# A change to a kernel

A Trainium2 kernel in Tile for eight cores. Each change is traced through the code before it is run; then its result is given, and at the end why.

## The inputs

From the reference program:

~~~python
D_MODEL = 1024
BATCH = 1
SEQ = 2048
DEPTH = 1
N_META = 16
MIX_WIDTH = 2 * D_MODEL
DN_HEAD_DIM = 128
DN_WIDTH = D_MODEL
DN_HEADS = DN_WIDTH // DN_HEAD_DIM
DN_CONV = 4
CHUNK = 64
SC_WIDTH = MIX_WIDTH - DN_WIDTH
SC_CONV = 3
EPS = 1e-6
SPLITS = (
    3 * DN_WIDTH,
    4 * DN_WIDTH,
    4 * DN_WIDTH + DN_HEADS,
    4 * DN_WIDTH + 2 * DN_HEADS,
    4 * DN_WIDTH + 2 * DN_HEADS + SC_WIDTH,
    4 * DN_WIDTH + 2 * DN_HEADS + 2 * SC_WIDTH,
    4 * DN_WIDTH + 2 * DN_HEADS + 3 * SC_WIDTH,
)
IN_COLS = 4 * DN_WIDTH + 2 * DN_HEADS + 4 * SC_WIDTH
kernel_name = "hymba_gdn_shortconv_hybrid"
_drawn_inputs = setup_float32
def setup_float32(seed: int = 0) -> dict:
    key = jax.random.key(0)
    ks = jax.random.split(key, 12)
    x = jax.random.normal(ks[0], (BATCH, SEQ, D_MODEL), jnp.float32)
    meta_tokens = jax.random.normal(ks[1], (N_META, D_MODEL), jnp.float32)
    norm_g = 1.0 + 0.02 * jax.random.normal(ks[2], (DEPTH, D_MODEL), jnp.float32)
    w_in = jax.random.normal(ks[3], (DEPTH, D_MODEL, IN_COLS), jnp.float32) * (D_MODEL ** -0.5)
    dn_conv_w = jax.random.normal(ks[4], (DEPTH, DN_CONV, 3 * DN_WIDTH), jnp.float32) * (DN_CONV ** -0.5)
    dn_A_log = jnp.log(jax.random.uniform(ks[5], (DEPTH, DN_HEADS), jnp.float32, 1.0, 16.0))
    dt = jnp.exp(jax.random.uniform(ks[6], (DEPTH, DN_HEADS), jnp.float32, np.log(1e-3), np.log(1e-1)))
    dn_dt_bias = dt + jnp.log(-jnp.expm1(-dt))
    dn_out_g = 1.0 + 0.02 * jax.random.normal(ks[7], (DEPTH, DN_HEAD_DIM), jnp.float32)
    sc_conv_w = jax.random.normal(ks[8], (DEPTH, SC_CONV, SC_WIDTH), jnp.float32) * (SC_CONV ** -0.5)
    w_out = jax.random.normal(ks[9], (DEPTH, MIX_WIDTH, D_MODEL), jnp.float32) * (MIX_WIDTH ** -0.5)
    final_g = 1.0 + 0.02 * jax.random.normal(ks[10], (D_MODEL,), jnp.float32)
    return {"x": x, "meta_tokens": meta_tokens, "norm_g": norm_g, "w_in": w_in,
            "dn_conv_w": dn_conv_w, "dn_A_log": dn_A_log, "dn_dt_bias": dn_dt_bias,
            "dn_out_g": dn_out_g, "sc_conv_w": sc_conv_w, "w_out": w_out, "final_g": final_g}
def setup_float32(seed=0):
    import zlib
    import numpy as np
    out = dict(_drawn_inputs(seed))
    spreads = {}
    factors = {'meta_tokens': 3.271, 'norm_g': 2.956, 'dn_out_g': 7.781, 'final_g': 2.921}
    for name, (base, spread) in spreads.items():
        noise = np.random.default_rng([zlib.crc32(name.encode()), seed]).standard_normal(out[name].shape)
        drawn = base * np.exp(spread * noise) if base else spread * noise
        out[name] = __import__('jax').numpy.asarray(drawn.astype(out[name].dtype))
    for name, factor in factors.items():
        out[name] = (out[name] * factor).astype(out[name].dtype)
    return out
def setup_inputs():
    return {k: jnp.asarray(v).astype(jnp.bfloat16) for k, v in setup_float32(0).items()}
~~~

## The kernel

This version passes the check below.

~~~python
import numpy as np
import ml_dtypes
import concourse.bass as bass
from concourse import mybir
BF = mybir.dt.bfloat16
F32 = mybir.dt.float32
ALU = mybir.AluOpType
ACTF = mybir.ActivationFunctionType
GROUP = [list(range(8))]
D = 1024
NM = 16
NT = 17
POS = NT * 128
EPS = 1e-6
LEVELS = (2, 4, 8, 16, 32, 64)
NEG = -1e30
def input_shard_spec():
    return {}
def _consts():
    i = np.arange(128)
    ident = np.eye(128, dtype=np.float32)
    cum = (i[:, None] <= i[None, :]).astype(np.float32)
    strict = np.where(i[None, :] > i[:, None], 0.0, NEG).astype(np.float32)
    incl = np.where(i[None, :] >= i[:, None], 0.0, NEG).astype(np.float32)
    m1t = ((i[None, :] == i[:, None] + 1) & (i[:, None] % 2 == 0)).astype(np.float32)
    lev = []
    for b in LEVELS:
        even = np.array([c for c in range(128) if (c // b) % 2 == 0])
        lev.append((i[:, None] // b == even[None, :] // b + 1).astype(np.float32))
    bf = np.concatenate([ident, strict, incl, m1t] + lev, axis=1)
    return bf.astype(ml_dtypes.bfloat16), cum
def kernel(tc, ins, outs):
    nc = tc.nc
    out = outs[0]
    V, S, P, T = nc.vector, nc.scalar, nc.gpsimd, nc.tensor
    x, w_in, w_out = ins["x"], ins["w_in"], ins["w_out"]
    pid = nc.partition_id()
    cbf, cf32 = _consts()
    cbf_d = nc.inline_tensor(cbf, name="cbf")
    cf32_d = nc.inline_tensor(cf32, name="cf32")
    def after(inst, dep):
        tc.add_manual_dep(inst.ins, dep.ins.name,
                          mybir.DependencyInfo(mybir.DependencyClass.Sync, mybir.DependencyReason.DATA), reason="order")
    with (
        tc.sbuf_pool(name="big", bufs=1) as big,
        tc.sbuf_pool(name="work", bufs=2) as work,
        tc.psum_pool(name="ps", bufs=1) as ps,
    ):
        xo = big.tile([128, 2, D], BF, name="xo")
        for i in range(2):
            nc.sync.dma_start(out=xo[:, i, :], in_=x[0, bass.ds(pid * 128 + i * 1024, 128), :])
        C = big.tile([128, cbf.shape[1]], BF, name="C")
        nc.scalar.dma_start(out=C[:], in_=cbf_d[:, :])
        pr = big.tile([24, 128], BF, name="pr")
        nc.scalar.dma_start(out=pr[0:8, :], in_=ins["norm_g"][0].rearrange("(k p) -> k p", p=128))
        xm = big.tile([NM, D], BF, name="xm")
        nc.scalar.dma_start(out=xm[:], in_=ins["meta_tokens"][:, :])
        ident = C[:, 0:128]
        strict = C[:, 128:256]
        incl = C[:, 256:384]
        m1t = C[:, 384:512]
        levm = {b: C[:, 512 + 64 * n:576 + 64 * n] for n, b in enumerate(LEVELS)}
        cw = ins["dn_conv_w"]
        for j in range(4):
            nc.sync.dma_start(
                out=pr[8 + 3 * j:11 + 3 * j, :],
                in_=cw[0, j].rearrange("(s c) -> s c", s=3)[:, bass.ds(pid * 128, 128)],
            )
        nc.sync.dma_start(out=pr[20:23, :], in_=ins["sc_conv_w"][0, :, bass.ds(pid * 128, 128)])
        nc.sync.dma_start(out=pr[23:24, :], in_=ins["dn_out_g"][:, :])
        wv = w_in[0].rearrange("(k p) c -> p k c", p=128)
        wqkv = big.tile([128, 3, 8, 128], BF, name="wqkv", tag="wqkv")
        for s in range(3):
            nc.sync.dma_start(out=wqkv[:, s], in_=wv[:, :, bass.ds(pid * 128 + s * 1024, 128)])
        cum = big.tile([128, 128], F32, name="cum")
        nc.sync.dma_start(out=cum[:], in_=cf32_d[:, :])
        hd = big.tile([128, 2], BF, name="hd")
        nc.sync.dma_start(out=hd[:, 0:1], in_=ins["dn_A_log"][0:1, bass.ds(pid, 1)].to_broadcast([128, 1]))
        nc.sync.dma_start(out=hd[:, 1:2], in_=ins["dn_dt_bias"][0:1, bass.ds(pid, 1)].to_broadcast([128, 1]))
        onesf = big.tile([128, 128], F32, name="onesf")
        V.memset(onesf[:], 1.0)
        ones1 = big.tile([128, 1], BF, name="ones1")
        V.memset(ones1[:], 1.0)
        mhalf = big.tile([128, 4], F32, name="mhalf")
        V.memset(mhalf[:], -0.5)
        eb = big.tile([128, 1], F32, name="eb")
        V.memset(eb[:], EPS)
        hm = big.tile([128, 8, 128], BF, name="hm")
        V.memset(hm[:], 0.0)
        hmine = [big.tile([128, 8, 128], BF, name=f"hmine{i}") for i in range(2)]
        hx = [big.tile([128, 8, 8, 128], BF, name=f"hx{i}", tag=f"hx{i}") for i in range(2)]
        def rsq(a):
            p, n = a.shape
            P.tensor_scalar(a, a, EPS, None, ALU.add)
            P.tensor_tensor(a, a, mhalf[0:p, 0:n], ALU.pow)
        def scaled(src, n):
            sq = work.tile([128, D], BF, name="sq", bufs=1)
            ss = work.tile([128, 1], F32, name="ss")
            S.activation(sq[:n], src, ACTF.Square, scale=1.0 / 32, accum_out=ss[:n])
            rsq(ss[:n])
            xs = work.tile([128, D], BF, name="xs", tag="xs")
            V.tensor_scalar(xs[:n], src, ss[:n], None, ALU.mult)
            return xs
        def transp(xs, n, q):
            pt = ps.tile([128, 4, 128], F32, name="pt", tag="mm", bufs=2)
            for k in range(4):
                T.matmul(pt[:, k, 0:n], lhsT=xs[:n, (4 * q + k) * 128:(4 * q + k + 1) * 128],
                         rhs=ident[0:n, 0:n], start=True, stop=True)
            return pt
        xs0 = scaled(xo[:, 0, :], 128)
        pp = ps.tile([128, 24], F32, name="pp", tag="d", bufs=4)
        T.matmul(pp[:], lhsT=pr[:], rhs=ident[0:24, 0:24], start=True, stop=True)
        prT = big.tile([128, 24], F32, name="prT")
        V.tensor_copy(prT[:, 0:20], pp[:, 0:20])
        V.tensor_scalar(prT[:, 20:23], pp[:, 20:23], 0.5, None, ALU.mult)
        V.tensor_copy(prT[:, 23:24], pp[:, 23:24])
        dog = prT[:, 23:24]
        gT = prT[:, 0:8]
        bc = []
        with tc.collective(replica_groups=GROUP, shared_outs=[hx[0][:], hx[1][:]], sems=2) as cc:
            for i in range(2):
                xs = xs0 if i == 0 else scaled(xo[:, 1, :], 128)
                for q in range(2):
                    pt = transp(xs, 128, q)
                    V.tensor_tensor(hmine[i][:, 4 * q:4 * q + 4, :], pt[:],
                                    gT[:, 4 * q:4 * q + 4].unsqueeze(2).to_broadcast([128, 4, 128]), ALU.mult)
                cc.remote_dma_broadcast_einops(
                    hx[i][:].rearrange("p r k t -> p r (k t)"), hmine[i][:].rearrange("p k t -> p (k t)"),
                    remote_sem=cc.sems[i], repeat="R p c -> S p R c")
                bc.append(cc.last_trigger)
            for i in range(2):
                cc.wait_inc(cc.sems[i], 16, acquire=[hx[i][:]])
        xs = scaled(xm[:], NM)
        for q in range(2):
            pt = transp(xs, NM, q)
            V.tensor_tensor(hm[:, 4 * q:4 * q + 4, 112:128], pt[:, :, 0:NM],
                            gT[:, 4 * q:4 * q + 4].unsqueeze(2).to_broadcast([128, 4, NM]), ALU.mult)
        def late(o, i_):
            after(nc.sync.dma_start(out=o, in_=i_), bc[0])
        wz = big.tile([128, 8, 130], BF, name="wz")
        late(wz[:, :, 0:128], wv[:, :, bass.ds(pid * 128 + 3072, 128)])
        late(wz[:, :, 128:129], wv[:, :, bass.ds(pid + 4096, 1)])
        late(wz[:, :, 129:130], wv[:, :, bass.ds(pid + 4104, 1)])
        wsc = big.tile([128, 4, 8, 128], BF, name="wsc")
        for s in (1, 2, 0, 3):
            late(wsc[:, s], wv[:, :, bass.ds(pid * 128 + 4112 + s * 1024, 128)])
        wo = big.tile([128, 16, D], BF, name="wo")
        wov = w_out[0].rearrange("(k p) c -> p k c", p=128)
        for n in range(4):
            late(wo[:, 4 * n:4 * n + 4, :], wov[:, 4 * n:4 * n + 4, :])
        fg = big.tile([128, D], BF, name="fg")
        late(fg[:], ins["final_g"][:].unsqueeze(0).to_broadcast([128, D]))
        qk = big.tile([128, 2, POS], BF, name="qk")
        vT = big.tile([128, POS], BF, name="vT")
        P.memset(qk[:, :, 0:112], 0.0)
        P.memset(vT[:, 0:112], 0.0)
        pre = [big.tile([128, 3 + NM + 2048], BF, name=f"pre{s}", tag=f"pre{s}") for s in range(3)]
        for s in range(3):
            P.memset(pre[s][:, 0:3], 0.0)
        pss = ps.tile([128, 2, NT], F32, name="pss", tag="o", bufs=1)
        def proj(w, wi, dst_ps):
            for k in range(8):
                rhs = hm[:, k, 112:128] if wi == 0 else hx[(wi - 1) // 2][:, 4 * ((wi - 1) % 2):4 * ((wi - 1) % 2) + 4, k, :]
                T.matmul(dst_ps, lhsT=w[:, k, :], rhs=rhs, start=(k == 0), stop=(k == 7))
        def span(wi):
            return (0, NM) if wi == 0 else (NM + 512 * (wi - 1), 512)
        def qkv_window(wi):
            t0, n = span(wi)
            for s in (2, 1, 0):
                pm = ps.tile([128, 512], F32, name="pm", tag="mm", bufs=2)
                proj(wqkv[:, s], wi, pm[:, 0:n])
                S.copy(pre[s][:, 3 + t0:3 + t0 + n], pm[:, 0:n])
                cv = work.tile([128, 512], BF, name="cv")
                taps = [prT[:, 8 + 3 * j + s:9 + 3 * j + s] for j in range(4)]
                src = [pre[s][:, t0 + j:t0 + j + n] for j in range(4)]
                if s == 2:
                    P.tensor_scalar(cv[:, 0:n], src[0], taps[0], None, ALU.mult)
                    for j in range(1, 4):
                        tp = work.tile([128, 512], BF, name="tp")
                        P.tensor_scalar(tp[:, 0:n], src[j], taps[j], None, ALU.mult)
                        P.tensor_tensor(cv[:, 0:n], cv[:, 0:n], tp[:, 0:n], ALU.add)
                else:
                    V.tensor_scalar(cv[:, 0:n], src[0], taps[0], None, ALU.mult)
                    for j in range(1, 4):
                        V.scalar_tensor_tensor(cv[:, 0:n], src[j], taps[j], cv[:, 0:n], ALU.mult, ALU.add)
                dst = (qk[:, s, :] if s < 2 else vT[:])[:, 112 + t0:112 + t0 + n]
                S.activation(dst, cv[:, 0:n], ACTF.Silu)
            lo, hi = (0, 128) if wi == 0 else (112 + t0, 112 + t0 + n)
            sqk = work.tile([128, 2, 512], BF, name="sqk", bufs=1)
            V.tensor_tensor(sqk[:, :, 0:hi - lo], qk[:, :, lo:hi], qk[:, :, lo:hi], ALU.mult)
            for c in range(lo // 128, hi // 128):
                for s in range(2):
                    T.matmul(pss[:, s, c:c + 1], lhsT=sqk[:, s, c * 128 - lo:(c + 1) * 128 - lo], rhs=ones1[:],
                             start=True, stop=True)
        for wi in range(5):
            qkv_window(wi)
        zs = big.tile([128, NT, 128], BF, name="zs")
        ab = big.tile([128, 2, NT], F32, name="ab")
        for g0 in range(0, NT, 3):
            cs = list(range(g0, min(NT, g0 + 3)))
            pz = ps.tile([128, 3, 130], F32, name="pz", tag="mm", bufs=2)
            for n, c in enumerate(cs):
                w, cc_ = (c - 1) // 4, (c - 1) % 4
                for k in range(8):
                    l = hm[:, k, :] if c == 0 else hx[w // 2][:, 4 * (w % 2) + cc_, k, :]
                    T.matmul(pz[:, n, :], lhsT=l, rhs=wz[:, k, :], start=(k == 0), stop=(k == 7))
            m = len(cs)
            S.activation(zs[:, g0:g0 + m, :], pz[:, 0:m, 0:128], ACTF.Silu)
            V.tensor_copy(ab[:, :, g0:g0 + m].rearrange("p s c -> p c s"), pz[:, 0:m, 128:130])
        lnr = big.tile([128, 2, NT], F32, name="lnr")
        S.activation(lnr[:], pss[:], ACTF.Ln, bias=eb[:])
        V.tensor_scalar(lnr[:, 0, :], lnr[:, 0, :], -0.5, -0.5 * float(np.log(128.0)), ALU.mult, ALU.add)
        V.tensor_scalar(lnr[:, 1, :], lnr[:, 1, :], -0.5, None, ALU.mult)
        hdf = big.tile([128, 2], F32, name="hdf")
        V.tensor_copy(hdf[:], hd[:])
        na = big.tile([128, 1], F32, name="na")
        S.activation(na[:], hdf[:, 0:1], ACTF.Exp)
        V.tensor_scalar(na[:], na[:], -1.0, None, ALU.mult)
        V.tensor_scalar(ab[:, 0, :], ab[:, 0, :], hdf[:, 1:2], None, ALU.add)
        V.tensor_scalar(ab[:, 1, :], ab[:, 1, :], -1.0, None, ALU.mult)
        sp = big.tile([128, 2, NT], F32, name="sp")
        V.scalar_tensor_tensor(sp[:], ab[:], -1.0, ab[:], ALU.mult, ALU.min)
        S.activation(sp[:], sp[:], ACTF.Exp)
        S.activation(sp[:], sp[:], ACTF.Ln, bias=1.0)
        V.scalar_tensor_tensor(sp[:], ab[:], 0.0, sp[:], ALU.max, ALU.add)
        g = big.tile([128, NT], F32, name="g")
        V.tensor_scalar(g[:], sp[:, 0, :], na[:], None, ALU.mult)
        pg = ps.tile([128, 2, NT], F32, name="pg", tag="d", bufs=4)
        T.matmul(pg[:, 0, :], lhsT=cum[:], rhs=g[:], start=True, stop=True)
        T.matmul(pg[:, 1, :], lhsT=onesf[:], rhs=g[:], start=True, stop=True)
        G = big.tile([128, 2, NT], F32, name="G")
        V.tensor_copy(G[:], pg[:])
        Gc, Gt = G[:, 0, :], G[:, 1, :]
        b1 = big.tile([128, NT], F32, name="b1")
        V.tensor_tensor(b1[:], lnr[:, 1, :], Gc, ALU.subtract)
        e = big.tile([128, 2, NT], F32, name="e")
        V.tensor_tensor(e[:, 0, :], lnr[:, 0, :], Gc, ALU.add)
        V.tensor_tensor(e[:, 1, :], lnr[:, 1, :], Gc, ALU.add)
        V.tensor_tensor(e[:, 1, :], e[:, 1, :], sp[:, 1, :], ALU.subtract)
        ehl = big.tile([128, 2, 2, NT], BF, name="ehl")
        V.tensor_copy(ehl[:, 0], e[:])
        V.tensor_tensor(ehl[:, 1], e[:], ehl[:, 0], ALU.subtract)
        tmp = big.tile([128, NT], F32, name="tmp")
        V.tensor_tensor(tmp[:], Gt, b1[:], ALU.add)
        skd = big.tile([128, NT], F32, name="skd")
        S.activation(skd[:], tmp[:], ACTF.Exp)
        beta = big.tile([128, NT], F32, name="beta")
        S.activation(beta[:], sp[:, 1, :], ACTF.Exp, scale=-1.0)
        gl = big.tile([128, NT], F32, name="gl")
        S.activation(gl[:], Gt, ACTF.Exp)
        s2 = big.tile([128, NT], F32, name="s2")
        S.activation(s2[:], e[:, 1, :], ACTF.Exp)
        V.tensor_scalar(s2[:], s2[:], -1.0, None, ALU.mult)
        mixc = [big.tile([128, 8, 128], BF, name=f"mixc{i}") for i in range(2)]
        mixd = [big.tile([128, 8, 128], BF, name=f"mixd{i}") for i in range(2)]
        ch = big.tile([128, 2 + NM + 2048], BF, name="ch", tag="pre0")
        P.memset(ch[:, 0:2], 0.0)
        def sc_window(wi):
            t0, n = span(wi)
            pc = ps.tile([128, 512], F32, name="pc", tag="mm", bufs=2)
            proj(wsc[:, 1], wi, pc[:, 0:n])
            scc = work.tile([128, 512], BF, name="scc")
            S.copy(scc[:, 0:n], pc[:, 0:n])
            ph = ps.tile([128, 512], F32, name="ph", tag="mm", bufs=2)
            proj(wsc[:, 2], wi, ph[:, 0:n])
            V.tensor_tensor(ch[:, 2 + t0:2 + t0 + n], ph[:, 0:n], scc[:, 0:n], ALU.mult)
            if wi == 0:
                return
            y = work.tile([128, 512], BF, name="y", tag="cv")
            V.tensor_scalar(y[:], ch[:, t0:t0 + n], prT[:, 20:21], None, ALU.mult)
            for j in range(1, 3):
                V.scalar_tensor_tensor(y[:], ch[:, t0 + j:t0 + j + n], prT[:, 20 + j:21 + j], y[:], ALU.mult, ALU.add)
            pb = ps.tile([128, 512], F32, name="pb", tag="mm", bufs=2)
            proj(wsc[:, 0], wi, pb[:])
            yb = work.tile([128, 512], BF, name="yb")
            V.tensor_tensor(yb[:], pb[:], y[:], ALU.mult)
            pz = ps.tile([128, 512], F32, name="pzz", tag="mm", bufs=2)
            proj(wsc[:, 3], wi, pz[:])
            th = work.tile([128, 512], BF, name="th")
            S.activation(th[:], pz[:], ACTF.Tanh, scale=0.5)
            zz = work.tile([128, 512], BF, name="zz", tag="tp")
            V.scalar_tensor_tensor(zz[:], th[:], 1.0, pz[:], ALU.add, ALU.mult)
            w = wi - 1
            P.tensor_tensor(mixc[w // 2][:, 4 * (w % 2):4 * (w % 2) + 4, :], yb[:].rearrange("p (s t) -> p s t", t=128),
                            zz[:].rearrange("p (s t) -> p s t", t=128), ALU.mult)
        yfull = {}
        for b in LEVELS:
            for par in range(2):
                yt = big.tile([128, 4, 128], BF, name=f"yf{b}_{par}")
                P.memset(yt[:], 0.0)
                yfull[b, par] = yt
        Sf = big.tile([128, 128], F32, name="Sf")
        V.memset(Sf[:], 0.0)
        Sb = None
        def dp(shape, name):
            return ps.tile(shape, F32, name=name, tag="d", bufs=4)
        class Grp:
            pass
        def st_decay(G_):
            cs, n = G_.cs, G_.n
            p0, p1, W = cs[0] * 128, (cs[-1] + 1) * 128, n * 128
            pe2 = dp([128, 4, 128], "pe2")
            for m, c in enumerate(cs):
                for t in range(2):
                    T.matmul(pe2[:, m, :], lhsT=ehl[:, t, 0, c:c + 1].to_broadcast([128, 128]), rhs=ident,
                             start=(m == 0 and t == 0), stop=(t == 1), skip_group_check=True)
            F = work.tile([128, 512], BF, name="F")
            S.activation(F[:, 0:W], pe2[:, 0:n, :].rearrange("p c t -> p (c t)"), ACTF.Exp)
            G_.qd = qd = work.tile([128, 512], BF, name="qd")
            P.tensor_tensor(qd[:, 0:W], qk[:, 0, p0:p1], F[:, 0:W], ALU.mult)
            T.matmul(pe2[:, 0:n, :], lhsT=ident, rhs=incl.unsqueeze(1).to_broadcast([128, n, 128]), start=False, stop=True,
                     skip_group_check=True)
            G_.D2 = D2 = work.tile([128, 4, 128], BF, name="D2")
            for m, c in enumerate(cs):
                S.activation(D2[:, m, :], pe2[:, m, :], ACTF.Exp, bias=b1[:, c:c + 1])
            pe1 = dp([128, 4, 128], "pe1")
            T.matmul(pe1[:, 0:n, :], lhsT=ident, rhs=strict.unsqueeze(1).to_broadcast([128, n, 128]), start=True, stop=False,
                     skip_group_check=True)
            for m, c in enumerate(cs):
                for t in range(2):
                    T.matmul(pe1[:, m, :], lhsT=ehl[:, t, 1, c:c + 1].to_broadcast([128, 128]), rhs=ident,
                             start=False, stop=(t == 1), skip_group_check=True)
            G_.D1 = D1 = work.tile([128, 4, 128], BF, name="D1")
            for m, c in enumerate(cs):
                S.activation(D1[:, m, :], pe1[:, m, :], ACTF.Exp, bias=b1[:, c:c + 1])
        def st_prod(G_):
            cs, n = G_.cs, G_.n
            G_.nT = nT = work.tile([128, 4, 128], BF, name="nT")
            G_.kq = kq = work.tile([128, 4, 2, 128], BF, name="kq")
            for h in range(0, n, 2):
                m2 = min(2, n - h)
                pk = dp([128, 2, 256], "pk")
                for m in range(h, h + m2):
                    c = cs[m]
                    T.matmul(pk[:, m - h, :], lhsT=qk[:, 1, c * 128:(c + 1) * 128], rhs=qk[:, :, c * 128:(c + 1) * 128],
                             start=True, stop=True)
                V.scalar_tensor_tensor(nT[:, h:h + m2, :], pk[:, 0:m2, 128:256], -1.0, G_.D1[:, h:h + m2, :], ALU.mult, ALU.mult)
                V.tensor_tensor(kq[:, h:h + m2, 1, :], pk[:, 0:m2, 0:128], G_.D2[:, h:h + m2, :], ALU.mult)
        def st_tok(G_):
            cs, n, kq = G_.cs, G_.n, G_.kq
            G_.vn = vn = work.tile([128, 4, 2, 128], BF, name="vn")
            for h in range(0, n, 2):
                m2 = min(2, n - h)
                pt = dp([128, 2, 256], "ptk")
                for m in range(h, h + m2):
                    c = cs[m]
                    T.matmul(pt[:, m - h, 0:128], lhsT=qk[:, 1, c * 128:(c + 1) * 128], rhs=ident, start=True, stop=True)
                    T.matmul(pt[:, m - h, 128:256], lhsT=vT[:, c * 128:(c + 1) * 128], rhs=ident, start=True, stop=True)
                    S.activation(kq[:, m, 0, :], pt[:, m - h, 0:128], ACTF.Copy, scale=skd[:, c:c + 1])
                    S.activation(vn[:, m, 1, :], pt[:, m - h, 0:128], ACTF.Copy, scale=s2[:, c:c + 1])
                    S.activation(vn[:, m, 0, :], pt[:, m - h, 128:256], ACTF.Copy, scale=beta[:, c:c + 1])
        def st_init(G_):
            n = G_.n
            G_.XX = XX = work.tile([128, 2, 4, 128], BF, name="XX")
            P.tensor_tensor(XX[:, 1, 0:n, :], G_.nT[:, 0:n, :], m1t.unsqueeze(1).to_broadcast([128, n, 128]), ALU.mult)
            P.tensor_tensor(XX[:, 1, 0:n, :], XX[:, 1, 0:n, :], ident.unsqueeze(1).to_broadcast([128, n, 128]), ALU.add)
            px = dp([128, 4, 128], "px")
            for m in range(n):
                T.matmul(px[:, m, :], lhsT=XX[:, 1, m, :], rhs=ident, start=True, stop=True)
            S.copy(XX[:, 0, 0:n, :], px[:, 0:n, :])
        def st_level(G_, b):
            n, XX, nT = G_.n, G_.XX, G_.nT
            nb = 64 // b
            Y = yfull[b, G_.gi % 2]
            vX = XX[:].rearrange("p s c (m two b) -> p s c m two b", two=2, b=b)
            vY = Y[:].rearrange("p c (m two b) -> p c m two b", two=2, b=b)
            py = dp([128, 4, 64], "py")
            for m in range(n):
                T.matmul(py[:, m, :], lhsT=nT[:, m, :], rhs=vX[:, 0, m, :, 0, :], start=True, stop=True)
            V.tensor_tensor(vY[:, 0:n, :, 0, :], py[:, 0:n, :].rearrange("p c (m b) -> p c m b", b=b),
                            levm[b].rearrange("p (m b) -> p m b", b=b).unsqueeze(1).to_broadcast([128, n, nb, b]), ALU.mult)
            pz = dp([128, 2, 4, 64], "pz2")
            for m in range(n):
                T.matmul(pz[:, 1, m, :], lhsT=Y[:, m, :], rhs=vX[:, 1, m, :, 1, :], start=True, stop=True)
            if b == 64:
                V.tensor_tensor(vX[:, 1, 0:n, 0, 1, :], pz[:, 1, 0:n, :], vX[:, 1, 0:n, 0, 1, :], ALU.add)
                return
            for m in range(n):
                T.matmul(pz[:, 0, m, :], lhsT=XX[:, 1, m, :], rhs=vY[:, m, :, 0, :], start=True, stop=True)
            a = XX[:]
            both = bass.AP(a.tensor, a.offset, [a.ap[0], [512 + b, 2], [2 * b, n * nb], [1, b]])
            src = pz[:, :, 0:n, :].rearrange("p s c (m b) -> p s (c m) b", b=b)
            V.tensor_tensor(both, src, both, ALU.add)
        def st_uw(G_):
            n, kq = G_.n, G_.kq
            G_.uw = uw = work.tile([128, 4, 2, 128], BF, name="uw")
            G_.at = at = work.tile([128, 4, 128], BF, name="at")
            G_.qe = qe = work.tile([128, 4, 128], BF, name="qe")
            for h in range(0, n, 2):
                m2 = min(2, n - h)
                pu = dp([128, 2, 256], "pu")
                for m in range(h, h + m2):
                    T.matmul(pu[:, m - h, :], lhsT=G_.XX[:, 1, m, :], rhs=G_.vn[:, m, :, :], start=True, stop=True)
                S.copy(uw[:, h:h + m2, :, :], pu[:, 0:m2, :].rearrange("p c (s d) -> p c s d", s=2))
            for h in range(0, n, 2):
                m2 = min(2, n - h)
                pa = dp([128, 2, 256], "pa")
                for m in range(h, h + m2):
                    T.matmul(pa[:, m - h, :], lhsT=uw[:, m, 1, :], rhs=kq[:, m, :, :], start=True, stop=True)
                S.copy(at[:, h:h + m2, :], pa[:, 0:m2, 0:128])
                V.tensor_tensor(qe[:, h:h + m2, :], pa[:, 0:m2, 128:256],
                                G_.qd[:, h * 128:(h + m2) * 128].rearrange("p (c d) -> p c d", d=128), ALU.add)
        def st_scan(G_):
            nonlocal Sb
            cs, n, kq, uw = G_.cs, G_.n, G_.kq, G_.uw
            po = None
            for m, c in enumerate(cs):
                if c < NT - 1:
                    pS = ps.tile([128, 128], F32, name="pS", tag="s", bufs=1)
                    T.matmul(pS[:], lhsT=kq[:, m, 0, :], rhs=uw[:, m, 0, :], start=True, stop=(c == 0))
                    if c > 0:
                        T.matmul(pS[:], lhsT=G_.at[:, m, :], rhs=Sb[:], start=False, stop=True)
                So = Sb
                if c < NT - 1:
                    Sb = work.tile([128, 128], BF, name="Sb", bufs=3)
                    V.scalar_tensor_tensor(Sb[:], Sf[:], gl[:, c:c + 1], pS[:], ALU.mult, ALU.add)
                    V.scalar_tensor_tensor(Sf[:], Sf[:], gl[:, c:c + 1], pS[:], ALU.mult, ALU.add)
                if c > 0:
                    if po is None:
                        po = ps.tile([128, 4, 128], F32, name="po", tag="o", bufs=1)
                    T.matmul(po[:, m, :], lhsT=kq[:, m, 1, :], rhs=uw[:, m, 0, :], start=True, stop=False)
                    T.matmul(po[:, m, :], lhsT=G_.qe[:, m, :], rhs=So[:], start=False, stop=True)
            G_.po = po
        def st_out(G_):
            cs, n, po = G_.cs, G_.n, G_.po
            c0 = cs[0]
            so = work.tile([128, 4], F32, name="so")
            og = work.tile([128, 4, 128], BF, name="og")
            for m in range(n):
                S.activation(og[:, m, :], po[:, m, :], ACTF.Square, scale=float(128 ** -0.5), accum_out=so[:, m:m + 1])
            rsq(so[:])
            og = work.tile([128, 4, 128], BF, name="og")
            for m, c in enumerate(cs):
                V.scalar_tensor_tensor(og[:, m, :], po[:, m, :], so[:, m:m + 1], zs[:, c, :], ALU.mult, ALU.mult)
            pot = dp([128, 4, 128], "pot")
            for m in range(n):
                T.matmul(pot[:, m, :], lhsT=og[:, m, :], rhs=ident, start=True, stop=True)
            w = (c0 - 1) // 4
            S.activation(mixd[w // 2][:, 4 * (w % 2):4 * (w % 2) + 4, :], pot[:], ACTF.Copy, scale=dog)
        mixcr = [big.tile([128, 8, 128], BF, name=f"mixcr{i}", tag=f"pre{i + 1}") for i in range(2)]
        mixdr = [big.tile([128, 8, 128], BF, name=f"mixdr{i}", tag=("wqkv", "ydr")[i]) for i in range(2)]
        fin = [big.tile([128, 8, D], BF, name=f"fin{i}", tag=f"hx{i}") for i in range(2)]
        def exchange(dst, src):
            with tc.collective(replica_groups=GROUP, shared_outs=[dst[:]], sems=1) as cc:
                cc.remote_dma_broadcast_einops(dst[:], src[:], remote_sem=cc.sems[0], rearrange="R p S c -> S p R c")
                cc.wait_inc(cc.sems[0], 16, acquire=[dst[:]])
        def out_proj(i):
            hf = work.tile([128, D], F32, name="hf", bufs=1)
            pws = [ps.tile([128, 512], F32, name="pw", tag="mm", bufs=2) for _ in range(2)]
            for s, mr in ((1, mixcr[i]), (0, mixdr[i])):
                for q in range(2):
                    for r in range(8):
                        T.matmul(pws[q][:], lhsT=mr[:, r, :], rhs=wo[:, s * 8 + r, q * 512:(q + 1) * 512],
                                 start=(s == 1 and r == 0), stop=(s == 0 and r == 7))
            for q in range(2):
                V.tensor_tensor(hf[:, q * 512:(q + 1) * 512], pws[q][:], xo[:, i, q * 512:(q + 1) * 512], ALU.add)
            sq = work.tile([128, D], BF, name="sq", bufs=1)
            ss = work.tile([128, 1], F32, name="ss")
            S.activation(sq[:], hf[:], ACTF.Square, scale=1.0 / 32, accum_out=ss[:])
            rsq(ss[:])
            of = work.tile([128, D], BF, name="of", tag="xs")
            V.scalar_tensor_tensor(of[:], hf[:], ss[:], fg[:], ALU.mult, ALU.mult)
            with tc.collective(replica_groups=GROUP, shared_outs=[fin[i][:]], sems=1) as cc:
                cc.remote_dma_broadcast_einops(fin[i][:], of[:], remote_sem=cc.sems[0], repeat="R p c -> S p R c")
                cc.wait_inc(cc.sems[0], 16, acquire=[fin[i][:]])
            nc.sync.dma_start(out=out[0, i * 1024:(i + 1) * 1024, :].rearrange("(r p) c -> p r c", p=128), in_=fin[i][:])
        def run(groups, fillers):
            gs = []
            for gi, cs in groups:
                o = Grp()
                o.gi, o.cs, o.n = gi, cs, len(cs)
                gs.append(o)
            for f in (st_decay, st_prod, st_tok, st_init):
                for o in gs:
                    f(o)
            for b in LEVELS:
                for o in gs:
                    st_level(o, b)
            for o in gs:
                st_uw(o)
            for o in gs:
                st_scan(o)
                if o.cs[0] > 0:
                    st_out(o)
        run([(0, [0])], [])
        sc_window(0)
        for i in range(2):
            run([(1 + 2 * i, list(range(1 + 8 * i, 5 + 8 * i))), (2 + 2 * i, list(range(5 + 8 * i, 9 + 8 * i)))], [])
            sc_window(1 + 2 * i)
            sc_window(2 + 2 * i)
            exchange(mixcr[i], mixc[i])
            exchange(mixdr[i], mixd[i])
            out_proj(i)
~~~

## The check

Each version is built for the chip and then run in the instruction-level simulator with its race detector on. The run must end, and the outputs must be finite and agree with the reference within bounds. A version can fail by a data race, a semaphore race, a deadlock, NaN or inf, wrong values, a read of memory that it has not written, or a refusal by the build. The simulator fills memory that was never written with NaN and refuses most reads of bytes that still belong to an earlier tile. Tile gives a tile its slot at its first write; tiles of one tag take their slots in the order in which the code first writes them, while other ready work may be reordered; a deadlock over slots is found when the kernel is built.

## Change 1, to the kernel above

~~~diff
--- before.py
+++ after.py
@@ -85,9 +85,9 @@
         V.memset(mhalf[:], -0.5)
         eb = big.tile([128, 1], F32, name="eb")
         V.memset(eb[:], EPS)
-        hm = big.tile([128, 8, 128], BF, name="hm")
+        hm = big.tile([128, 8, 128], BF, name="hm", tag="hm")
         V.memset(hm[:], 0.0)
-        hmine = [big.tile([128, 8, 128], BF, name=f"hmine{i}") for i in range(2)]
+        hmine = [big.tile([128, 8, 128], BF, name=f"hmine{i}", tag=f"hmine{i}") for i in range(2)]
         hx = [big.tile([128, 8, 8, 128], BF, name=f"hx{i}", tag=f"hx{i}") for i in range(2)]
         def rsq(a):
             p, n = a.shape
@@ -159,9 +159,14 @@
             P.memset(pre[s][:, 0:3], 0.0)
         pss = ps.tile([128, 2, NT], F32, name="pss", tag="o", bufs=1)
         def proj(w, wi, dst_ps):
+            for _ in gproj(w, wi, dst_ps):
+                pass
+        def gproj(w, wi, dst_ps):
             for k in range(8):
                 rhs = hm[:, k, 112:128] if wi == 0 else hx[(wi - 1) // 2][:, 4 * ((wi - 1) % 2):4 * ((wi - 1) % 2) + 4, k, :]
                 T.matmul(dst_ps, lhsT=w[:, k, :], rhs=rhs, start=(k == 0), stop=(k == 7))
+                if wi:
+                    yield
         def span(wi):
             return (0, NM) if wi == 0 else (NM + 512 * (wi - 1), 512)
         def qkv_window(wi):
@@ -170,30 +175,30 @@
                 pm = ps.tile([128, 512], F32, name="pm", tag="mm", bufs=2)
                 proj(wqkv[:, s], wi, pm[:, 0:n])
                 S.copy(pre[s][:, 3 + t0:3 + t0 + n], pm[:, 0:n])
-                cv = work.tile([128, 512], BF, name="cv")
+                cv = work.tile([128, 512], BF, name="cv", tag="cv", bufs=3)
                 taps = [prT[:, 8 + 3 * j + s:9 + 3 * j + s] for j in range(4)]
-                src = [pre[s][:, t0 + j:t0 + j + n] for j in range(4)]
-                if s == 2:
-                    P.tensor_scalar(cv[:, 0:n], src[0], taps[0], None, ALU.mult)
-                    for j in range(1, 4):
-                        tp = work.tile([128, 512], BF, name="tp")
-                        P.tensor_scalar(tp[:, 0:n], src[j], taps[j], None, ALU.mult)
-                        P.tensor_tensor(cv[:, 0:n], cv[:, 0:n], tp[:, 0:n], ALU.add)
-                else:
-                    V.tensor_scalar(cv[:, 0:n], src[0], taps[0], None, ALU.mult)
-                    for j in range(1, 4):
-                        V.scalar_tensor_tensor(cv[:, 0:n], src[j], taps[j], cv[:, 0:n], ALU.mult, ALU.add)
+                S.activation(cv[:, 0:n], pm[:, 0:n], ACTF.Copy, scale=taps[3])
+                for j in range(3):
+                    V.scalar_tensor_tensor(cv[:, 0:n], pre[s][:, t0 + j:t0 + j + n], taps[j], cv[:, 0:n], ALU.mult, ALU.add)
                 dst = (qk[:, s, :] if s < 2 else vT[:])[:, 112 + t0:112 + t0 + n]
                 S.activation(dst, cv[:, 0:n], ACTF.Silu)
             lo, hi = (0, 128) if wi == 0 else (112 + t0, 112 + t0 + n)
-            sqk = work.tile([128, 2, 512], BF, name="sqk", bufs=1)
+            sqk = work.tile([128, 2, 512], BF, name="sqk", tag="xs")
             V.tensor_tensor(sqk[:, :, 0:hi - lo], qk[:, :, lo:hi], qk[:, :, lo:hi], ALU.mult)
+            return sqk, lo, hi
+        def ssq(args):
+            sqk, lo, hi = args
             for c in range(lo // 128, hi // 128):
                 for s in range(2):
                     T.matmul(pss[:, s, c:c + 1], lhsT=sqk[:, s, c * 128 - lo:(c + 1) * 128 - lo], rhs=ones1[:],
                              start=True, stop=True)
+        ms = tc.manual_schedule(engines={mybir.EngineType.PE})
+        ms.__enter__()
+        pend = []
         for wi in range(5):
-            qkv_window(wi)
+            pend.append(qkv_window(wi))
+            if wi >= 2:
+                ssq(pend.pop(0))
         zs = big.tile([128, NT, 128], BF, name="zs")
         ab = big.tile([128, 2, NT], F32, name="ab")
         for g0 in range(0, NT, 3):
@@ -207,6 +212,85 @@
             m = len(cs)
             S.activation(zs[:, g0:g0 + m, :], pz[:, 0:m, 0:128], ACTF.Silu)
             V.tensor_copy(ab[:, :, g0:g0 + m].rearrange("p s c -> p c s"), pz[:, 0:m, 128:130])
+        while pend:
+            ssq(pend.pop(0))
+        mixc = [big.tile([128, 8, 128], BF, name=f"mixc{i}") for i in range(2)]
+        mixd = [big.tile([128, 8, 128], BF, name=f"mixd{i}") for i in range(2)]
+        ch = big.tile([128, 2 + NM + 2048], BF, name="ch", tag="pre0")
+        P.memset(ch[:, 0:2], 0.0)
+        def sc_window(wi):
+            t0, n = span(wi)
+            pc = ps.tile([128, 512], F32, name="pc", tag="mm", bufs=2)
+            yield from gproj(wsc[:, 1], wi, pc[:, 0:n])
+            scc = work.tile([128, 512], BF, name="scc", tag="cv", bufs=3)
+            S.copy(scc[:, 0:n], pc[:, 0:n])
+            ph = ps.tile([128, 512], F32, name="ph", tag="mm", bufs=2)
+            yield from gproj(wsc[:, 2], wi, ph[:, 0:n])
+            V.tensor_tensor(ch[:, 2 + t0:2 + t0 + n], ph[:, 0:n], scc[:, 0:n], ALU.mult)
+            if wi == 0:
+                return
+            y = work.tile([128, 512], BF, name="y", tag="cv", bufs=3)
+            V.tensor_scalar(y[:], ch[:, t0:t0 + n], prT[:, 20:21], None, ALU.mult)
+            for j in range(1, 3):
+                V.scalar_tensor_tensor(y[:], ch[:, t0 + j:t0 + j + n], prT[:, 20 + j:21 + j], y[:], ALU.mult, ALU.add)
+            pb = ps.tile([128, 512], F32, name="pb", tag="mm", bufs=2)
+            yield from gproj(wsc[:, 0], wi, pb[:])
+            yb = y
+            V.tensor_tensor(yb[:], pb[:], y[:], ALU.mult)
+            pz = ps.tile([128, 512], F32, name="pzz", tag="mm", bufs=2)
+            yield from gproj(wsc[:, 3], wi, pz[:])
+            th = work.tile([128, 512], BF, name="th")
+            S.activation(th[:], pz[:], ACTF.Tanh, scale=0.5)
+            zz = th
+            V.scalar_tensor_tensor(zz[:], th[:], 1.0, pz[:], ALU.add, ALU.mult)
+            w = wi - 1
+            P.tensor_tensor(mixc[w // 2][:, 4 * (w % 2):4 * (w % 2) + 4, :], yb[:].rearrange("p (s t) -> p s t", t=128),
+                            zz[:].rearrange("p (s t) -> p s t", t=128), ALU.mult)
+        def fillers():
+            for wi in range(5):
+                yield from sc_window(wi)
+                if wi in (2, 4):
+                    exchange(mixcr[wi // 2 - 1], mixc[wi // 2 - 1])
+            for i in range(2):
+                yield from out_sc(i)
+        mixcr = [big.tile([128, 8, 128], BF, name=f"mixcr{i}", tag=f"hmine{i}") for i in range(2)]
+        mixdr = [big.tile([128, 8, 128], BF, name=f"mixdr{i}", tag=("wqkv", "hm")[i]) for i in range(2)]
+        fin = [big.tile([128, 8, D], BF, name=f"fin{i}", tag=f"hx{i}") for i in range(2)]
+        hf = [big.tile([128, D], F32, name=f"hf{i}", tag=f"pre{i + 1}") for i in range(2)]
+        def exchange(dst, src):
+            with tc.collective(replica_groups=GROUP, shared_outs=[dst[:]], sems=1) as cc:
+                cc.remote_dma_broadcast_einops(dst[:], src[:], remote_sem=cc.sems[0], rearrange="R p S c -> S p R c")
+                cc.wait_inc(cc.sems[0], 16, acquire=[dst[:]])
+        def out_half(mr, s, q):
+            pw = ps.tile([128, 512], F32, name="pw", tag="mm", bufs=2)
+            for r in range(8):
+                T.matmul(pw[:], lhsT=mr[:, r, :], rhs=wo[:, s * 8 + r, q * 512:(q + 1) * 512],
+                         start=(r == 0), stop=(r == 7))
+                yield
+            return pw
+        def out_sc(i):
+            for q in range(2):
+                pw = yield from out_half(mixcr[i], 1, q)
+                V.tensor_tensor(hf[i][:, q * 512:(q + 1) * 512], pw[:], xo[:, i, q * 512:(q + 1) * 512], ALU.add)
+        def out_dn(i):
+            h = hf[i]
+            for q in range(2):
+                pw = yield from out_half(mixdr[i], 0, q)
+                V.tensor_tensor(h[:, q * 512:(q + 1) * 512], pw[:], h[:, q * 512:(q + 1) * 512], ALU.add)
+            sq = work.tile([128, D], BF, name="sq", bufs=1)
+            ss = work.tile([128, 1], F32, name="ss")
+            S.activation(sq[:], h[:], ACTF.Square, scale=1.0 / 32, accum_out=ss[:])
+            rsq(ss[:])
+            of = work.tile([128, D], BF, name="of", tag="xs")
+            V.scalar_tensor_tensor(of[:], h[:], ss[:], fg[:], ALU.mult, ALU.mult)
+            with tc.collective(replica_groups=GROUP, shared_outs=[fin[i][:]], sems=1) as cc:
+                cc.remote_dma_broadcast_einops(fin[i][:], of[:], remote_sem=cc.sems[0], repeat="R p c -> S p R c")
+                cc.wait_inc(cc.sems[0], 16, acquire=[fin[i][:]])
+            nc.sync.dma_start(out=out[0, i * 1024:(i + 1) * 1024, :].rearrange("(r p) c -> p r c", p=128), in_=fin[i][:])
+        FL = fillers()
+        def fill(k):
+            for _ in range(k):
+                next(FL, None)
         lnr = big.tile([128, 2, NT], F32, name="lnr")
         S.activation(lnr[:], pss[:], ACTF.Ln, bias=eb[:])
         V.tensor_scalar(lnr[:, 0, :], lnr[:, 0, :], -0.5, -0.5 * float(np.log(128.0)), ALU.mult, ALU.add)
@@ -223,6 +307,7 @@
         S.activation(sp[:], sp[:], ACTF.Exp)
         S.activation(sp[:], sp[:], ACTF.Ln, bias=1.0)
         V.scalar_tensor_tensor(sp[:], ab[:], 0.0, sp[:], ALU.max, ALU.add)
+        fill(24)
         g = big.tile([128, NT], F32, name="g")
         V.tensor_scalar(g[:], sp[:, 0, :], na[:], None, ALU.mult)
         pg = ps.tile([128, 2, NT], F32, name="pg", tag="d", bufs=4)
@@ -251,38 +336,6 @@
         s2 = big.tile([128, NT], F32, name="s2")
         S.activation(s2[:], e[:, 1, :], ACTF.Exp)
         V.tensor_scalar(s2[:], s2[:], -1.0, None, ALU.mult)
-        mixc = [big.tile([128, 8, 128], BF, name=f"mixc{i}") for i in range(2)]
-        mixd = [big.tile([128, 8, 128], BF, name=f"mixd{i}") for i in range(2)]
-        ch = big.tile([128, 2 + NM + 2048], BF, name="ch", tag="pre0")
-        P.memset(ch[:, 0:2], 0.0)
-        def sc_window(wi):
-            t0, n = span(wi)
-            pc = ps.tile([128, 512], F32, name="pc", tag="mm", bufs=2)
-            proj(wsc[:, 1], wi, pc[:, 0:n])
-            scc = work.tile([128, 512], BF, name="scc")
-            S.copy(scc[:, 0:n], pc[:, 0:n])
-            ph = ps.tile([128, 512], F32, name="ph", tag="mm", bufs=2)
-            proj(wsc[:, 2], wi, ph[:, 0:n])
-            V.tensor_tensor(ch[:, 2 + t0:2 + t0 + n], ph[:, 0:n], scc[:, 0:n], ALU.mult)
-            if wi == 0:
-                return
-            y = work.tile([128, 512], BF, name="y", tag="cv")
-            V.tensor_scalar(y[:], ch[:, t0:t0 + n], prT[:, 20:21], None, ALU.mult)
-            for j in range(1, 3):
-                V.scalar_tensor_tensor(y[:], ch[:, t0 + j:t0 + j + n], prT[:, 20 + j:21 + j], y[:], ALU.mult, ALU.add)
-            pb = ps.tile([128, 512], F32, name="pb", tag="mm", bufs=2)
-            proj(wsc[:, 0], wi, pb[:])
-            yb = work.tile([128, 512], BF, name="yb")
-            V.tensor_tensor(yb[:], pb[:], y[:], ALU.mult)
-            pz = ps.tile([128, 512], F32, name="pzz", tag="mm", bufs=2)
-            proj(wsc[:, 3], wi, pz[:])
-            th = work.tile([128, 512], BF, name="th")
-            S.activation(th[:], pz[:], ACTF.Tanh, scale=0.5)
-            zz = work.tile([128, 512], BF, name="zz", tag="tp")
-            V.scalar_tensor_tensor(zz[:], th[:], 1.0, pz[:], ALU.add, ALU.mult)
-            w = wi - 1
-            P.tensor_tensor(mixc[w // 2][:, 4 * (w % 2):4 * (w % 2) + 4, :], yb[:].rearrange("p (s t) -> p s t", t=128),
-                            zz[:].rearrange("p (s t) -> p s t", t=128), ALU.mult)
         yfull = {}
         for b in LEVELS:
             for par in range(2):
@@ -295,7 +348,11 @@
         def dp(shape, name):
             return ps.tile(shape, F32, name=name, tag="d", bufs=4)
         class Grp:
-            pass
+            def t(self, name):
+                return name if self.n > 1 else name + "_0"
+            @property
+            def b(self):
+                return 4 if self.n > 1 else 1
         def st_decay(G_):
             cs, n = G_.cs, G_.n
             p0, p1, W = cs[0] * 128, (cs[-1] + 1) * 128, n * 128
@@ -304,13 +361,13 @@
                 for t in range(2):
                     T.matmul(pe2[:, m, :], lhsT=ehl[:, t, 0, c:c + 1].to_broadcast([128, 128]), rhs=ident,
                              start=(m == 0 and t == 0), stop=(t == 1), skip_group_check=True)
-            F = work.tile([128, 512], BF, name="F")
+            F = work.tile([128, W], BF, name="F", tag=G_.t("F"), bufs=G_.b)
             S.activation(F[:, 0:W], pe2[:, 0:n, :].rearrange("p c t -> p (c t)"), ACTF.Exp)
-            G_.qd = qd = work.tile([128, 512], BF, name="qd")
+            G_.qd = qd = F
             P.tensor_tensor(qd[:, 0:W], qk[:, 0, p0:p1], F[:, 0:W], ALU.mult)
             T.matmul(pe2[:, 0:n, :], lhsT=ident, rhs=incl.unsqueeze(1).to_broadcast([128, n, 128]), start=False, stop=True,
                      skip_group_check=True)
-            G_.D2 = D2 = work.tile([128, 4, 128], BF, name="D2")
+            G_.D2 = D2 = work.tile([128, n, 128], BF, name="D2", tag=G_.t("D2"), bufs=G_.b)
             for m, c in enumerate(cs):
                 S.activation(D2[:, m, :], pe2[:, m, :], ACTF.Exp, bias=b1[:, c:c + 1])
             pe1 = dp([128, 4, 128], "pe1")
@@ -320,13 +377,13 @@
                 for t in range(2):
                     T.matmul(pe1[:, m, :], lhsT=ehl[:, t, 1, c:c + 1].to_broadcast([128, 128]), rhs=ident,
                              start=False, stop=(t == 1), skip_group_check=True)
-            G_.D1 = D1 = work.tile([128, 4, 128], BF, name="D1")
+            G_.D1 = D1 = work.tile([128, n, 128], BF, name="D1", tag=G_.t("D1"), bufs=G_.b)
             for m, c in enumerate(cs):
                 S.activation(D1[:, m, :], pe1[:, m, :], ACTF.Exp, bias=b1[:, c:c + 1])
         def st_prod(G_):
             cs, n = G_.cs, G_.n
-            G_.nT = nT = work.tile([128, 4, 128], BF, name="nT")
-            G_.kq = kq = work.tile([128, 4, 2, 128], BF, name="kq")
+            G_.nT = nT = work.tile([128, n, 128], BF, name="nT", tag=G_.t("nT"), bufs=G_.b)
+            G_.kq = kq = work.tile([128, n, 2, 128], BF, name="kq", tag=G_.t("kq"), bufs=G_.b)
             for h in range(0, n, 2):
                 m2 = min(2, n - h)
                 pk = dp([128, 2, 256], "pk")
@@ -338,7 +395,7 @@
                 V.tensor_tensor(kq[:, h:h + m2, 1, :], pk[:, 0:m2, 0:128], G_.D2[:, h:h + m2, :], ALU.mult)
         def st_tok(G_):
             cs, n, kq = G_.cs, G_.n, G_.kq
-            G_.vn = vn = work.tile([128, 4, 2, 128], BF, name="vn")
+            G_.vn = vn = work.tile([128, n, 2, 128], BF, name="vn", tag=G_.t("vn"), bufs=G_.b)
             for h in range(0, n, 2):
                 m2 = min(2, n - h)
                 pt = dp([128, 2, 256], "ptk")
@@ -351,7 +408,7 @@
                     S.activation(vn[:, m, 0, :], pt[:, m - h, 128:256], ACTF.Copy, scale=beta[:, c:c + 1])
         def st_init(G_):
             n = G_.n
-            G_.XX = XX = work.tile([128, 2, 4, 128], BF, name="XX")
+            G_.XX = XX = work.tile([128, 2, n, 128], BF, name="XX", tag=G_.t("XX"), bufs=G_.b + 1)
             P.tensor_tensor(XX[:, 1, 0:n, :], G_.nT[:, 0:n, :], m1t.unsqueeze(1).to_broadcast([128, n, 128]), ALU.mult)
             P.tensor_tensor(XX[:, 1, 0:n, :], XX[:, 1, 0:n, :], ident.unsqueeze(1).to_broadcast([128, n, 128]), ALU.add)
             px = dp([128, 4, 128], "px")
@@ -378,14 +435,14 @@
             for m in range(n):
                 T.matmul(pz[:, 0, m, :], lhsT=XX[:, 1, m, :], rhs=vY[:, m, :, 0, :], start=True, stop=True)
             a = XX[:]
-            both = bass.AP(a.tensor, a.offset, [a.ap[0], [512 + b, 2], [2 * b, n * nb], [1, b]])
+            both = bass.AP(a.tensor, a.offset, [a.ap[0], [n * 128 + b, 2], [2 * b, n * nb], [1, b]])
             src = pz[:, :, 0:n, :].rearrange("p s c (m b) -> p s (c m) b", b=b)
             V.tensor_tensor(both, src, both, ALU.add)
         def st_uw(G_):
             n, kq = G_.n, G_.kq
-            G_.uw = uw = work.tile([128, 4, 2, 128], BF, name="uw")
-            G_.at = at = work.tile([128, 4, 128], BF, name="at")
-            G_.qe = qe = work.tile([128, 4, 128], BF, name="qe")
+            G_.uw = uw = work.tile([128, n, 2, 128], BF, name="uw", tag=G_.t("XX"), bufs=G_.b + 1)
+            G_.at = at = work.tile([128, n, 128], BF, name="at", tag=G_.t("D1"), bufs=G_.b)
+            G_.qe = qe = work.tile([128, n, 128], BF, name="qe", tag=G_.t("D2"), bufs=G_.b)
             for h in range(0, n, 2):
                 m2 = min(2, n - h)
                 pu = dp([128, 2, 256], "pu")
@@ -411,6 +468,7 @@
                     if c > 0:
                         T.matmul(pS[:], lhsT=G_.at[:, m, :], rhs=Sb[:], start=False, stop=True)
                 So = Sb
+                fill(1)
                 if c < NT - 1:
                     Sb = work.tile([128, 128], BF, name="Sb", bufs=3)
                     V.scalar_tensor_tensor(Sb[:], Sf[:], gl[:, c:c + 1], pS[:], ALU.mult, ALU.add)
@@ -437,57 +495,36 @@
                 T.matmul(pot[:, m, :], lhsT=og[:, m, :], rhs=ident, start=True, stop=True)
             w = (c0 - 1) // 4
             S.activation(mixd[w // 2][:, 4 * (w % 2):4 * (w % 2) + 4, :], pot[:], ACTF.Copy, scale=dog)
-        mixcr = [big.tile([128, 8, 128], BF, name=f"mixcr{i}", tag=f"pre{i + 1}") for i in range(2)]
-        mixdr = [big.tile([128, 8, 128], BF, name=f"mixdr{i}", tag=("wqkv", "ydr")[i]) for i in range(2)]
-        fin = [big.tile([128, 8, D], BF, name=f"fin{i}", tag=f"hx{i}") for i in range(2)]
-        def exchange(dst, src):
-            with tc.collective(replica_groups=GROUP, shared_outs=[dst[:]], sems=1) as cc:
-                cc.remote_dma_broadcast_einops(dst[:], src[:], remote_sem=cc.sems[0], rearrange="R p S c -> S p R c")
-                cc.wait_inc(cc.sems[0], 16, acquire=[dst[:]])
-        def out_proj(i):
-            hf = work.tile([128, D], F32, name="hf", bufs=1)
-            pws = [ps.tile([128, 512], F32, name="pw", tag="mm", bufs=2) for _ in range(2)]
-            for s, mr in ((1, mixcr[i]), (0, mixdr[i])):
-                for q in range(2):
-                    for r in range(8):
-                        T.matmul(pws[q][:], lhsT=mr[:, r, :], rhs=wo[:, s * 8 + r, q * 512:(q + 1) * 512],
-                                 start=(s == 1 and r == 0), stop=(s == 0 and r == 7))
-            for q in range(2):
-                V.tensor_tensor(hf[:, q * 512:(q + 1) * 512], pws[q][:], xo[:, i, q * 512:(q + 1) * 512], ALU.add)
-            sq = work.tile([128, D], BF, name="sq", bufs=1)
-            ss = work.tile([128, 1], F32, name="ss")
-            S.activation(sq[:], hf[:], ACTF.Square, scale=1.0 / 32, accum_out=ss[:])
-            rsq(ss[:])
-            of = work.tile([128, D], BF, name="of", tag="xs")
-            V.scalar_tensor_tensor(of[:], hf[:], ss[:], fg[:], ALU.mult, ALU.mult)
-            with tc.collective(replica_groups=GROUP, shared_outs=[fin[i][:]], sems=1) as cc:
-                cc.remote_dma_broadcast_einops(fin[i][:], of[:], remote_sem=cc.sems[0], repeat="R p c -> S p R c")
-                cc.wait_inc(cc.sems[0], 16, acquire=[fin[i][:]])
-            nc.sync.dma_start(out=out[0, i * 1024:(i + 1) * 1024, :].rearrange("(r p) c -> p r c", p=128), in_=fin[i][:])
-        def run(groups, fillers):
-            gs = []
-            for gi, cs in groups:
-                o = Grp()
-                o.gi, o.cs, o.n = gi, cs, len(cs)
-                gs.append(o)
-            for f in (st_decay, st_prod, st_tok, st_init):
-                for o in gs:
-                    f(o)
-            for b in LEVELS:
-                for o in gs:
-                    st_level(o, b)
+        def mk(gi, cs):
+            o = Grp()
+            o.gi, o.cs, o.n = gi, cs, len(cs)
+            return o
+        fill(8)
+        g0 = mk(0, [0])
+        gs = [mk(1 + i, list(range(1 + 4 * i, 5 + 4 * i))) for i in range(4)]
+        for f in (st_decay, st_prod, st_tok, st_init):
+            f(g0)
             for o in gs:
-                st_uw(o)
+                f(o)
+        for b in LEVELS:
+            st_level(g0, b)
             for o in gs:
-                st_scan(o)
-                if o.cs[0] > 0:
-                    st_out(o)
-        run([(0, [0])], [])
-        sc_window(0)
-        for i in range(2):
-            run([(1 + 2 * i, list(range(1 + 8 * i, 5 + 8 * i))), (2 + 2 * i, list(range(5 + 8 * i, 9 + 8 * i)))], [])
-            sc_window(1 + 2 * i)
-            sc_window(2 + 2 * i)
-            exchange(mixcr[i], mixc[i])
-            exchange(mixdr[i], mixd[i])
-            out_proj(i)
+                st_level(o, b)
+                fill(2)
+        for o in [g0] + gs:
+            st_uw(o)
+            fill(1)
+        st_scan(g0)
+        for n, o in enumerate(gs):
+            st_scan(o)
+            st_out(o)
+            if n == 1:
+                exchange(mixdr[0], mixd[0])
+            if n == 2:
+                for _ in out_dn(0):
+                    pass
+        fill(1000)
+        exchange(mixdr[1], mixd[1])
+        for _ in out_dn(1):
+            pass
+        ms.__exit__(None, None, None)
~~~

### Trace

1. The hunks, in order.
 - `hm` and `hmine` gain tags `hm`, `hmine0`, `hmine1`, later shared with `mixdr[1]` and `mixcr`.
 - `gproj` becomes a generator with a yield per matmul when `wi` is not 0.
 - `qkv_window` takes its last tap from PSUM. `cv` has 3 slots, `sqk` moves to tag `xs`, and `ssq` is deferred through `pend`.
 - `manual_schedule` fixes PE in program order.
 - `sc_window`, the `mixcr` exchanges and `out_sc` become one generator `FL`. `hf[i]` takes tags `pre1`, `pre2`. The output projection splits into `out_sc` (writes `hf`) and `out_dn` (adds to `hf`).
 - `fill(24)` is added before `g`.
 - Group tiles are sized by `n`, with 4 slots (5 for `XX`); `qd`, `uw`, `at`, `qe` share `F`, `XX`, `D1`, `D2`.
 - `fill(1)` is added per chunk in `st_scan`.
 - The driver runs all five groups together, with `out_dn(0)` after the scan of `n == 2` and `fill(1000)` after the loop.

2. The convolution. Tap 3 of `pre[s][:, t0+3:...]` is the same data as `pm`, so `S.activation(cv, pm, Copy, scale=taps[3])` supplies it before bfloat16 rounding. Taps 0 to 2 follow on VectorE. ScalarE may read PSUM. Same sum, so this closes.

3. Does `pend` starve tag `xs`, with 2 slots? At wi=2, `sqk` 0 and 1 hold both slots and the third write waits for `ssq` of window 0. On PE that comes after window 2's projections. Those wait only for `pm` slots, freed by ScalarE, and ScalarE waits for `cv` slots freed by the tap sums and Silu of earlier passes. None of these depends on the third `sqk`, so there is no cycle. Windows 3 and 4 repeat it. The last two `ssq` calls run before `lnr` reads `pss`, so all 17 columns exist.

4. The `both` pattern. `XX` is now `[128, 2, n, 128]`, so the plane stride is n*128: 512 for n=4, 128 for n=1. The constant `[n * 128 + b, 2]` matches: plane 0 starts at column 0, plane 1 at column b. It stays inside the row.

5. Group slots. `uw` shares `XX` with 5 slots. Four `XX` are live, the first `uw` takes slot five, and `XX` of group 1 dies at its `pu` matmuls, before the second `uw`. For n=1, tag `XX_0` has 2 slots for `XX` and `uw`. `at` and `qe` take the slots of `D1` and `D2`, whose last reads are in `st_prod`. `F` is scaled in place and kept to `st_uw`: 4 groups, 4 slots. `yfull[b, gi % 2]` is reused by gi 0, 2, 4 and 1, 3, ordered by dependencies, with the odd halves left zero. Closes.

6. Space, in bytes per partition, padded to 32.
 - Large tiles: xo 4096, C 1792, pr 256, xm 2048, wqkv 6144, cum and onesf 1024, hm 2048, hmine 4096, hx 32768, wz 2080, wsc 8192, wo 32768, fg 2048, qk 8704, vT 4352, pre 3*4160 = 12480, zs 4352, mixc and mixd 8192, yfull 12288, Sf 512, small ones about 1920. Sum 152160.
 - Work: sq 2048, ss 64, xs 4096, cv 3072, th 2048, F, D2, D1 and nT 16384, kq 8192, vn 8192, XX 10240, Sb 768, so 64, og 2048, `_0` tiles 3072. Sum 60288.
 - Total 212448. The Trainium skill's SBUF page gives about 208 KiB usable, so about 400 bytes remain. It fits narrowly.

7. Shared tags. `hf[0]` is 4096 bytes in `pre1` (4134). `mixcr[0]` follows `hmine[0]`, last read by the first broadcast. `mixdr[1]` follows `hm`, last read in `sc_window(0)`. `mixdr[0]` follows `wqkv`. `fin[0]` follows `hx[0]`, last read by window 2. All the earlier reads are emitted before the new tile's first write.

8. Who writes `hf[0]` before its first read? The only writer that does not also read it is `out_sc`: `V.tensor_tensor(hf[i][...], pw[:], xo[...], ALU.add)`. It sits in `fillers()` after `for wi in range(5)`. The reader is `out_dn(0)`: `V.tensor_tensor(h[...], pw[:], h[...], ALU.add)`, emitted at `if n == 2`. The order depends on how far `FL` has advanced by then.

9. Counting yields needed. Window 0 yields nothing (`if wi: yield`). Windows 1 to 4 each have four projections of 8, so 32 each and 128 in all. `out_sc(0)` adds 8 for q=0 and 8 for q=1. The add for q=0 is emitted at the resumption after yield 136, and that for q=1 after yield 144. `exchange` yields nothing.

10. Counting yields taken. `fill(24)` gives 24 and `fill(8)` gives 32. Six levels by four groups by `fill(2)` is 48, giving 80. The `st_uw` loop over five groups gives 85. `st_scan(g0)` gives 86. The scans of n=0, 1, 2 add 4 each: 90, 94, 98. At `out_dn(0)` the generator has made 98 steps: windows 1 to 3 end at 96, so it stands two matmuls into `pc` of window 4. It is 39 resumptions short of the first write of `hf[0]`.

11. Can reordering save it? `manual_schedule` covers PE only, and other engines follow dependencies drawn from program order. In that order the add in `out_dn(0)` is the first access of `hf[0]`, and `out_sc(0)` comes in `fill(1000)`. That later write is a write after a read and is kept after it. So the add reads a slot last written by `pre[1]` under tag `pre1`, with no bytes ever written as `hf[0]`. This holds on every schedule.

12. Does a slot deadlock come first? At `out_dn(0)`, `pc` of window 4 holds one `mm` slot half filled, and its remaining matmuls are later on PE. `pw` for q=0 takes the other, which VectorE's add frees, and `pw` for q=1 can take that from the free pool. The add needs only `pw` and `hf[0]`. No cycle appears if slots come from the free pool; a strictly rotating allocator would stall here, and the printed code does not show it.

13. The second half. `fill(1000)` exhausts `FL` before `out_dn(1)`, so `hf[1]` is written first. That side is sound; only half 0 is out of order.

14. Forecast. The certain fault is the read of `hf[0]` before any write of it: `out_dn(0)` is emitted at step 98, while `out_sc(0)` first writes after step 136. The bytes are those of the earlier tile `pre[1]`, which the simulator refuses. If that read were let through, half 0 would lack its residual and short-convolution part. The slot stall of step 12 is only possible. The expected failure is a read of memory not written for that tile.

Verdict before the run: it reads memory that it has not written, or goes out of bounds (chance of passing: 4 in 100).

### Result

The version read memory that it had not written, or went out of bounds.

~~~text
concourse.bass_interp.WorkerFailure: Worker process crashed during simulation: 1 (exit code 1), 2 (exit code 1), 3 (exit code 1), 4 (exit code 1), 5 (exit code 1), 6 (exit code 1), 7 (exit code 1), 8 (exit code 1)
Worker 1 raised RuntimeError: Attempt to read data for sbuf tensor hf0_699 (id: 74) accessed memory that's potentially conflicting with
- pre1_239 (line 157, id: 39)
(The other workers' errors are in this exception's `raised`, and on stderr.)
~~~

## Trying a fix

Step 10, with step 8, already finds this fault: worker 1 reports hf0_699 (id 74) conflicting with pre1_239 (line 157, id 39), the earlier tile of tag `pre1`. `out_sc(0)` must be emitted before step 98; moving it behind the first `mixcr` exchange keeps the overlap.

~~~diff
--- before.py
+++ after.py
@@ -252,6 +252,5 @@
                 if wi in (2, 4):
                     exchange(mixcr[wi // 2 - 1], mixc[wi // 2 - 1])
-            for i in range(2):
-                yield from out_sc(i)
+                    yield from out_sc(wi // 2 - 1)
         mixcr = [big.tile([128, 8, 128], BF, name=f"mixcr{i}", tag=f"hmine{i}") for i in range(2)]
         mixdr = [big.tile([128, 8, 128], BF, name=f"mixdr{i}", tag=("wqkv", "hm")[i]) for i in range(2)]
~~~

Windows 1 and 2 take 64 yields and `out_sc(0)` 16, so both `hf[0]` writes are emitted by resumption 81, before 98. `out_dn(0)` then meets window 3's `pb` with two matmuls done, holding one `mm` slot. The failing version was built with `pc` open there, so the other slot should serve both `pw` tiles. `fill(1000)` still finishes `out_sc(1)`. A fault hidden in the later collectives remains possible. Chance of passing: 85 in 100.

The patched version passed the check.

The patch cures the fault: both adds of `out_sc(0)` now come before `out_dn(0)` in program order. The run, which was not on a chip, also shows that the open `pb` slot causes no deadlock.

"must be emitted before step 98" is too strict: resumption 98 itself still precedes `out_dn(0)`, and more `fill` steps could serve as well. Windows 3 and 4 move 16 steps later, PE waits for `mixcr[0]` earlier, and the order still rests on counts.

## Why change 1 failed

Tile takes dependencies from the order in which the code emits the accesses, so a write emitted after a read cannot supply that read. The check refuses most reads of bytes that still belong to an earlier tile, the add in `out_dn(0)` among them.

A chip would be harmed too (not run): the add would take old `pre1` bytes as float32. Before the change, one `out_proj` held both products and wrote `hf` before reading it.

The trace in hindsight. The forecast was right, by the true cause. Steps 8 to 11 decided it, and a recount of the yields needed and taken gives the same numbers. The byte total of step 6 also recounts to 212448. The failing version reached simulation, so its result settles the narrow fit of step 6 and the `mm` slot stall that step 12 left open: the build found no deadlock. Step 12 rested on a guess about the allocator and said so. The patched version meets the same pattern, with window 3's started `pb` in one slot while `out_dn(0)` uses the other, and it passes.

To carry over. When work moves into a generator advanced by counted `fill` calls, count the resumptions needed for each producer's write to be emitted and compare that with those made before the consumer's line. Place the producer early enough in the generator, or advance the generator past the producer's write before the consumer is emitted.
